# A change to a kernel

A Trainium2 kernel in raw Bass. Each change is traced through the code before it is run; then its result is given, and at the end why.

## The inputs

From the reference program:

~~~python
D_MODEL = 1024
BATCH = 1
SEQ = 2048
DEPTH = 1
DEC_BATCH = 8
DEC_SEQ = 1
PAST_LEN = 8192
PAGE_SIZE = 128
HEAD_DIM = 64
D_MIX = D_MODEL
A_HEADS = (D_MIX // 2) // HEAD_DIM
A_KV_HEADS = 1
B_HEADS = (D_MIX - A_HEADS * HEAD_DIM) // HEAD_DIM
B_KV_HEADS = 2
IDX_HEADS = 8
IDX_DIM = 64
TOPK_MAX = 256
ROPE_DIM = HEAD_DIM // 4
IDX_ROPE_DIM = IDX_DIM // 4
ROPE_THETA = 500000.0
N_META = 16
D_FF = ((8 * D_MODEL + 3 * 256 - 1) // (3 * 256)) * 256
Q_BLOCK = 128
LN_EPS = 1e-5
ALPHA = (2.0 * DEPTH) ** 0.25
BETA = (8.0 * DEPTH) ** -0.25
FORGET_BIAS_INIT = 3.0
FORGET_W_SCALE = 0.5
IN_SIZES = (A_HEADS * HEAD_DIM, A_KV_HEADS * HEAD_DIM, A_KV_HEADS * HEAD_DIM,
            IDX_HEADS * IDX_DIM, IDX_DIM, IDX_HEADS,
            B_HEADS * HEAD_DIM, B_KV_HEADS * HEAD_DIM, B_KV_HEADS * HEAD_DIM, B_HEADS)
N_IN = sum(IN_SIZES)
kernel_name = 'hybrid_dsa_fox_decode_step'
~~~

The reference program's inputs, by name, type and shape:

~~~text
x_prompt: float32 [1, 2048, 1024]
x_sample: float32 [8, 1, 1024]
cache_a_kv: float32 [1, 640, 128, 2, 1, 64]
cache_idx_k: float32 [1, 640, 128, 64]
cache_b_kv: float32 [1, 640, 128, 2, 2, 64]
cache_b_logf: float32 [1, 640, 128, 8]
page_table: int32 [8, 64]
meta: float32 [16, 1024]
ln_emb_g: float32 [1024]
ln_emb_b: float32 [1024]
w_in: float32 [1, 1024, 2000]
b_forget: float32 [1, 8]
w_o: float32 [1, 1024, 1024]
ln1_g: float32 [1, 1024]
ln1_b: float32 [1, 1024]
w_gate: float32 [1, 1024, 2816]
w_up: float32 [1, 1024, 2816]
w_down: float32 [1, 2816, 1024]
ln2_g: float32 [1, 1024]
ln2_b: float32 [1, 1024]
~~~

## The kernel

This version passes the check below. Parts that the changes do not touch are left out, as marked.

~~~python
from contextlib import ExitStack
import numpy as np
import concourse.bass as bass
from concourse import mybir
F32 = mybir.dt.float32
F32R = mybir.dt.float32r
I32 = mybir.dt.int32
ALU = mybir.AluOpType
ACT = mybir.ActivationFunctionType
AX = mybir.AxisListType
ds = bass.ds
P = 128
D = 1024
KD = D // P
N_META, SEQ, N_SAMPLE = 16, 2048, 8
TOTAL = N_META + SEQ
ALL = TOTAL + N_SAMPLE
TILES = -(-ALL // P)
ROWS = TILES * P
HD = 64
HEADS = 8
PAST, PAGE = 8192, 128
PAGES = PAST // PAGE
TOPK = 256
ROPE = 16
D_FF = 2816
EPS = 1e-5
ALPHA = 2.0 ** 0.25
QA, KA, VA, QI, KI, WI, QB, KB, VB, FL = 0, 512, 576, 640, 1152, 1216, 1224, 1736, 1864, 1992
# ... lines 30 to 36 stand in the diff
    eng.wait_ge(semaphore, value)
    if not isinstance(value, int):
        eng.nop(nofuse=True)
class Chain:
    def __init__(self, eng, sem):
        self.eng, self.sem, self.n, self.base = eng, sem, 0, 0
    def step(self, ins):
        ins.then_inc(self.sem, 1)
        self.n += 1
    def wait(self):
        self.eng.wait_ge(self.sem, self.base + self.n)
    def wait_alone(self):
        wait_alone(self.eng, self.sem, self.base + self.n)
    def start_loop(self, i, first, per):
        self.outer = self.n
        self.base = (i - first) * per
        self.n0 = self.n
    def end_loop(self, turns, per):
        assert self.n - self.n0 == per, (self.n - self.n0, per)
        self.base = 0
        self.n = self.n0 + turns * per
def layer_norm_stats(chain, x, stats, mv):
# ... lines 59 to 64 left out
def project(nc, X, RT, W_IN, LN_G, LN_B, BF, CONST, PN, QTA, QTB, KTD, HN, keep):
    ident, ones = keep["ident"], keep["ones"]
    with ExitStack() as ctx:
        def sb(name, shape, dt=F32):
            return ctx.enter_context(nc.sbuf_tensor(name, shape, dt))
        def sem(name):
            return ctx.enter_context(nc.semaphore(name))
# ... lines 72 to 86 left out
        q_aug = sb("q_aug", [P, HEADS, AUG])
        k_aug = sb("k_aug", [P, 2, AUG])
        qaiT = sb("qaiT", [P, 2, 4, P])
        qbT = sb("qbT", [AUG, 2, 4, P])
# ... lines 91 to 154 left out
            sp.dma_start(b_emb[:], LN_B.unsqueeze(0).to_broadcast([P, D])).then_inc(consts_here, 16)
            sp.dma_start(bf[:], BF.to_broadcast([P, HEADS])).then_inc(consts_here, 16)
            sp.dma_start(ident[:], CONST[0]).then_inc(consts_here, 16)
            sp.dma_start(tri[:], CONST[1]).then_inc(consts_here, 16)
            sp.dma_start(ones[:], CONST[2]).then_inc(consts_here, 16)
            def load_w(k):
                sp.dma_start(pn[k % 2][:], W_IN[k * P:(k + 1) * P, :]).then_inc(w_here[k % 2], 16)
            def load(t, p, i):
                if not (isinstance(t, int) and t < 2):
                    wait_alone(sp, x_free, t - 1)
                    wait_alone(sp, h_stored[p], 16 * i)
                sp.dma_start(x_in[p][:], X[ds(t * P, P), :]).then_inc(x_here[p], 16)
                sp.dma_start(rt[p][:], RT[ds(t * P, P), :]).then_inc(x_here[p], 16)
                if is_first(t):
                    for k in range(2):
                        load_w(k)
                elif isinstance(t, int) and t == 1:
                    for k in range(2, KD):
                        sp.wait_ge(w_low_done, k - 1)
                        load_w(k)
            tiles(sp, load)
        @block.gpsimd
# ... lines 177 to 183 stand in the diff
                pool.memset(q_aug[:, h, HD + h:HD + h + 1], 1.0).then_inc(pool_init, 1)
            def stage(t, p, i):
                wait_alone(pool, h_done, t + 1)
                pool.dma_start(HN[ds(t * P, P), :], x_in[p][:]).then_inc(h_stored[p], 16)
                wait_alone(pool, lf_done, t + 1)
                pool.dma_start(PN[ds(t * P, P), :], pn[p][:]).then_inc(pn_stored[p], 16)
                if not is_first(t):
                    wait_alone(pool, q_ps, t * 5)
                for c in range(2):
                    pool.tensor_copy(kdup[:, 0, c, :], pn[p][:, KA:KA + HD])
                    pool.tensor_copy(kdup[:, 1, c, :], pn[p][:, KI:KI + HD])
                pool.tensor_copy(q_aug[:, :, 0:HD], pn[p][:, QB:QB + 512].rearrange("p (h d) -> p h d", d=HD))
                pool.tensor_copy(k_aug[:, :, 0:HD],
                                 pn[p][:, KB:KB + 128].rearrange("p (h d) -> p h d", d=HD)).then_inc(kdup_done, 1)
                if not is_first(t):
                    store_q(t - 1)
            def store_q(t):
                wait_alone(pool, q_evac, 5 * (t + 1))
                pool.dma_start(QTA[ds(t * P, P), :], qaiT[:].rearrange("p a b c -> p (a b c)")).then_inc(q_stored, 16)
                pool.dma_start(QTB[ds(t * AUG, AUG), :], qbT[:].rearrange("p a b c -> p (a b c)")).then_inc(q_stored, 16)
                m, at = (N_META, 0) if is_first(t) else (P, t * P - (P - N_META))
                pool.dma_start(KTD[0:2, :, ds(at, m)].rearrange("a p n -> p a n"), kT[:, 0:2, 0:m]).then_inc(k_stored, 16)
                pool.dma_start(KTD[2:4, 0:AUG, ds(at, m)].rearrange("a p n -> p a n"), kT[0:AUG, 2:4, 0:m]).then_inc(k_stored, 16)
# ... lines 207 to 214 left out
        def _(pe):
# ... lines 216 to 224 left out
            def turn_q(t, p):
                pe.wait_ge(kdup_done, t + 1)
                pe.wait_ge(aug_done, t + 1)
                for b in range(5):
# ... lines 229 to 233 left out
                    for c in range(4):
# ... lines 235 to 240 left out
                        elif b == 2:
                            ins = pe.transpose(out[0:AUG, c, :], k_aug[:, c - 2, :], ident[:])
                        else:
                            ins = pe.transpose(out[0:AUG, c, :], q_aug[:, (b - 3) * 4 + c, :], ident[:])
# ... lines 245 to 283 left out
        def _(act):
            def tile(t, p, i):
# ... lines 286 to 301 left out
                act.activation(sp_l[:], sp_e[:], ACT.Ln, bias=ones[:, 0:1]).then_inc(spl_done, 1)
            def root(t):
                act.wait_ge(var_done, t + 1)
                act.activation(sd[:], mv[:, 1:2], ACT.Sqrt, bias=eps[:]).then_inc(sd_done, 1)
# ... lines 306 to 311 left out
            def copy_q(t):
                if not is_first(t):
                    act.wait_ge(q_stored, 32 * t)
                for b in (0, 1, 3, 4):
                    act.wait_ge(q_ps, t * 5 + b + 1)
                    out, rows = (qaiT[:, b], P) if b < 2 else (qbT[:, b - 3], AUG)
# ... lines 318 to 331 left out
        def _(v):
# ... lines 333 to 351 left out
            def augment(t):
                v.wait_ge(c_sum_ps, t + 1)
                v.wait_ge(kdup_done, t + 1)
                for g in range(2):
                    ch.step(v.tensor_scalar(k_aug[:, g, HD:HD + HEADS], c_ps, -8.0, None, ALU.mult))
                ch.step(v.tensor_scalar(q_aug[:, :, AUG - 1], c_ps, 8.0, None, ALU.mult))
# ... lines 358 to 394 left out
            def copy_k(t):
# ... lines 396 to 400 left out
                ch.step(v.tensor_copy(kT[0:AUG, 2:4], pQ[0:AUG, 0, 2 * P:4 * P].rearrange("p (a n) -> p a n", a=2)))
# ... lines 402 to 440 left out
SPAN = 1024
# ... lines 442 to 466 left out
def attend(nc, PN, QTA, QTB, KTD, MASK, MT, keep):
    ident = keep["ident"]
    LATE = 32
    with ExitStack() as ctx:
        def sb(name, shape, dt=F32):
            return ctx.enter_context(nc.sbuf_tensor("at_" + name, shape, dt))
        def sem(name):
            return ctx.enter_context(nc.semaphore(name))
# ... lines 475 to 484 left out
        qbT = sb("queries_b", [AUG, 2, 4, P])
        wi = [sb(f"wi{p}", [P, HEADS]) for p in range(2)]
        mask = sb("mask", [P, TOTAL])
        scores = [sb(f"scores{p}", [P, TOTAL]) for p in range(2)]
# ... lines 489 to 500 left out
        S = [ctx.enter_context(nc.psum_tensor(f"S{b}", [P, SPAN], F32)) for b in range(2)]
# ... lines 502 to 553 left out
        def _(sp):
# ... lines 555 to 560 left out
            def load_b(t):
                sp.dma_start(qbT[:].rearrange("p a b c -> p (a b c)"), QTB[ds((t + 1) * AUG, AUG), :]).then_inc(qb_here, 16)
# ... lines 563 to 583 left out
            for g in range(2):
                load_keys(sp, kbT[0:AUG, g], 2 + g, kb_here[0], 0, near)
# ... lines 586 to 590 left out
            with nc.allow_non_contiguous_dma(reason="rows of 256 and 512 bytes"):
# ... lines 592 to 601 left out
        def _(pool):
# ... lines 603 to 620 left out
            with nc.allow_non_contiguous_dma(reason="rows of 256 and 512 bytes"):
# ... lines 622 to 625 left out
            for g in range(2):
                load_keys(pool, kbT[0:AUG, g], 2 + g, kb_here[1], near, TOTAL)
# ... lines 628 to 639 left out
        def _(pe):
            state = dict(kind="ttr", run=0, group=0, tb=0, block=0, turned=[], ends=1)
            n = {k: Tally() for k in COUNTS}
            def unit(kind, n, matmuls):
# ... lines 644 to 647 left out
                    wait(pe, sems[state["before"]], n[state["before"]].at(state["run"] - 1))
                else:
                    wait(pe, sems[kind], n[kind].at(-1))
                out = S[n["full"].n % 2]
# ... lines 652 to 658 left out
            def logits_b(g, h, W, n):
                for c, w in spans(W):
                    unit("ttr", n, [(lo, min(512, w - lo), [(qbT[:, g, h, :], kbT[0:AUG, g, c + lo:c + min(w, lo + 512)])])
                                    for lo in range(0, w, 512)])
            def split_products(kind, q, high, low, W, n):
                for c, w in spans(W):
                    unit(kind, n, [(lo, min(512, w - lo), [(q, keys[:, c + lo:c + min(w, lo + 512)]) for keys in (high, low)])
                                   for lo in range(0, w, 512)])
            def turn(n, of):
                wait(pe, tr_copied, n["tr"].at(-state["ends"]))
                for h in range(4):
                    ins = pe.transpose(tr[state["tb"] % 2][:, h, :], of(h), ident[:])
# ... lines 671 to 689 left out
            def weigh(blocks, W, n, values):
                nb = W // P
                grp, bank = state["group"] % 2, state["group"] % 2
                for two in pairs(blocks):
                    if two[0] == 0:
# ... lines 695 to 700 left out
                    for kb in two:
# ... lines 702 to 704 left out
                    over = two[-1] == nb - 1
# ... lines 706 to 728 left out
            def values(g):
                return (lambda kb, keys: vb[0:keys, kb, g * HD:(g + 1) * HD]) if g < 2 else (lambda kb, keys: va[0:keys, kb, :])
# ... lines 731 to 762 left out
        def _(act):
            state = dict(group=0, tb=0)
            n = {k: Tally() for k in COUNTS}
            def softmax(W, n, h):
# ... lines 767 to 772 left out
                act.activation(row, row, ACT.Exp, bias=nmax[:, slot:slot + 1], scale=-1.0,
# ... lines 774 to 797 left out
            def relus(W, n):
                for c, w in spans(W):
# ... lines 800 to 803 left out
                    act.activation(relu[:, b, 0:w], S[b][:, 0:w], ACT.Relu, scale=HD ** -0.5 * HEADS ** -0.5).then_inc(relu_done, 1)
# ... lines 805 to 827 left out
        def _(v):
            state = dict(group=0, out=0)
            n = {k: Tally() for k in COUNTS}
            def logits(W, n, bias, h, read):
# ... lines 832 to 835 left out
                for k, (c, w) in enumerate(spans(W)):
# ... lines 837 to 841 left out
                    v.tensor_tensor_reduce(probs[:, grp, h, c:c + w], S[b][:, 0:w], bias[:, c:c + w], -HD ** -0.5,
# ... lines 843 to 858 left out
            def index_scores(t):
# ... lines 860 to 862 left out
                for h in range(HEADS):
                    for c, w in spans(width(t)):
# ... lines 865 to 870 left out
                        v.scalar_tensor_tensor(out=scores[t % 2][:, c:c + w], in0=relu[:, b, 0:w], scalar=wi[t % 2][:, h:h + 1],
                                               in1=(scores[t % 2] if h else mask_of(t))[:, c:c + w], op0=ALU.mult, op1=ALU.add)\
# ... lines 873 to 879 left out
            def search(t, steps):
                W = width(t)
                for step in steps:
                    if step == 0:
                        chained(n, v.memset(cand[:], 0))
                    chained(n, count_at_least(v, ties[:, 0:W], scores[t % 2][:, 0:W], cand[:], count[:]))
# ... lines 886 to 897 left out
            def tile(t):
# ... lines 899 to 901 left out
                bias = mask_of(t)
                for g in range(4):
                    if g == 2 and t >= FIRST_TOPK:
                        bias = scores[t % 2]
                        for ins in choose(v, bias[:, 0:W], ties[:, 0:W], cand[:], count[:], NEG):
                            chained(n, ins)
                        if t == FIRST_TOPK:
                            chained(n, v.tensor_tensor(bias[:, 0:W], bias[:, 0:W], mask_of(t), ALU.min))
                        if has_next_scores(t):
                            index_scores(t + 1)
                    for h in range(4):
# ... lines 913 to 919 left out
                        logits(W, n, bias, h, turned(t, g - 2) if t > 0 or g >= 2 else 0)
# ... lines 921 to 932 left out
def mix_out(nc, MT, HN, W_O, LN_G, LN_B, H1T, keep):
    ident = keep["ident"]
    with ExitStack() as ctx:
        def sb(name, shape, dt=F32):
            return ctx.enter_context(nc.sbuf_tensor(name, shape, dt))
        def sem(name):
            return ctx.enter_context(nc.semaphore(name))
# ... lines 940 to 1047 left out
        def _(act):
# ... lines 1049 to 1059 left out
            def tile(t, p, i, ln):
# ... lines 1061 to 1063 left out
                act.activation(sd[:], mv[:, 1:2], ACT.Sqrt, bias=eps[:]).then_inc(sd_done, 1)
# ... lines 1065 to 1109 left out
def feed_forward(nc, H1T, W_GATE, W_UP, W_DOWN, LN_G, LN_B, Y, keep):
    ident = keep["ident"]
    with ExitStack() as ctx:
        def sb(name, shape, dt=F32):
            return ctx.enter_context(nc.sbuf_tensor("ff_" + name, shape, dt))
        def sem(name):
            return ctx.enter_context(nc.semaphore("ff_" + name))
# ... lines 1117 to 1272 left out
        def _(act):
# ... lines 1274 to 1297 left out
            def rows(g, r, half, m, n):
# ... lines 1299 to 1301 left out
                act.activation(sd[0:m], mv[0:m, 1:2], ACT.Sqrt, bias=eps[0:m]).then_inc(sd_done, 1)
# ... lines 1303 to 1361 left out
NB = N_SAMPLE
RUN_I, RUN_A, RUN_B = 16, 8, 4
QUARTER = NB * 1024
SPLIT = 16
SPLIT_W = PAST // SPLIT + 1
NEW = SPLIT * SPLIT_W - 1
# ... lines 1368 to 1370 left out
def decode(nc, PN, PAGES, CACHE_A, CACHE_I, CACHE_B, CACHE_LF, CONST, PMOD, EXPAND, OWN, SEQS, SC, MT, keep):
    ident, ones = keep["ident"], keep["ones"]
    with ExitStack() as ctx:
        def sb(name, shape, dt=F32):
            return ctx.enter_context(nc.sbuf_tensor("de_" + name, shape, dt))
        def sem(name):
            return ctx.enter_context(nc.semaphore("de_" + name))
        after = sb("after", [P, P])
        same = sb("same", [P, P])
        sooner = sb("sooner", [P, P])
        expand = sb("expand", [NB, 2, P])
# ... lines 1382 to 1393 left out
        w_sel = sb("w_sel", [P, 2, NB])
        work = sb("work", [P, SPLIT * SPLIT_W])
        scores = work[0:NB]
        spread = sb("spread", [P, SPLIT_W])
        chosen = sb("chosen", [P, SPLIT_W])
        ties = sb("ties", [P, SPLIT_W])
# ... lines 1400 to 1404 left out
        lf = sb("lf", [P, 4, NB, RUN_B * HEADS])
        suffix = sb("suffix", [P, RUN_B, NB * HEADS])
        lf_all = sb("lf_all", [P, NB * HEADS])
        lf_later = sb("lf_later", [P, NB * HEADS])
        bias = sb("bias", [P, RUN_B, NB, 32])
        kT = sb("kT", [P, 8, 512])
        relu = sb("relu", [P, 2, 2, 512])
        relu_new = sb("relu_new", [P, 2])
        m_now = sb("m_now", [P, 2])
        neg_m = sb("neg_m", [P, 2])
        fall = sb("fall", [P, 2])
        shrink = sb("shrink", [P, 2])
        den_now = sb("den_now", [P, 2])
        m_old = {k: sb(f"m_old_{k}", [P, 2]) for k in "ba"}
        den = {k: sb(f"den_{k}", [P, 2]) for k in "ba"}
        o = {k: sb(f"o_{k}", [P, 2, w]) for k, w in (("b", P), ("a", HD))}
        sampT = work[:, 0:8 * P].rearrange("p (c n) -> p c n", c=8)
        relu_all = relu[:].rearrange("p a b c -> p (a b c)")
        keys_all = kT[:].rearrange("p a b -> p (a b)")
        new = relu_all[0:NB, 0:N_IN]
        prob = relu_all[:, 0:1024].rearrange("p (u n) -> p u n", u=2)
        pT = relu_all[:, 1024:1536].rearrange("p (a u r j h) -> p a u r j h", a=2, u=2, r=4, j=4)
# ... lines 1427 to 1432 stand in the diff
        S = ctx.enter_context(nc.psum_tensor("de_S", [P, 4, 512], F32))
        tr = ctx.enter_context(nc.psum_tensor("de_tr", [P, 2, 512], F32))
        po = ctx.enter_context(nc.psum_tensor("de_po", [P, 512], F32))
        pw = ctx.enter_context(nc.psum_tensor("de_pw", [P, 512], F32))
# ... lines 1437 to 1443 stand in the diff
        new_copied = sem("new_copied")
        v_new_ps = sem("v_new_ps")
        dots_ps = sem("dots_ps")
        relu_new_done = sem("relu_new_done")
        state_set = sem("state_set")
        i_here = [sem(f"i_here{p}") for p in range(4)]
        b_here = [sem(f"b_here{p}") for p in range(4)]
        a_here = [sem(f"a_here{p}") for p in range(4)]
        tr_full = sem("tr_full")
        tr_copied = sem("tr_copied")
        tr_copied_v = sem("tr_copied_v")
        i_qk = sem("i_qk")
        i_relu = sem("i_relu")
        i_w = sem("i_w")
        i_scored = sem("i_scored")
# ... lines 1459 to 1465 stand in the diff
        exp_done = sem("exp_done")
        pv_done = sem("pv_done")
        upd = sem("upd")
        o_done = sem("o_done")
        topk_step = sem("topk_step")
        total_ps = sem("total_ps")
        moved = sem("moved")
        last = sem("last")
        last_ps = sem("last_ps")
        sampled = sem("sampled")
        stored = sem("stored")
        GROUPS_I = 16
        STEPS = 32
        ADD_UPS = BITS + 2
        def of_group(G):
            return G // 4, G // 2 % 2, G % 2
        def kind(n):
            return "b" if n < 16 else "a"
        def unit_i(G, j):
            return 1 + 4 * G + j
        def unit_k(n, u, j):
            return 1 + 4 * GROUPS_I + (8 * n + (2 * (n - 1) if n else 0)) + 4 * u + j
        def unit_p(n, u):
            return unit_k(n + 1, 0, 0) + 8 + u if n + 1 < STEPS else unit_k(n, 0, 0) + 10 + u
        def count_copies():
# ... lines 1491 to 1493 left out
            for n in range(STEPS + 1):
                for j in range(4 if n < STEPS else 0):
# ... lines 1496 to 1513 left out
        @block.sync
        def _(sp):
            sp.dma_start(pages, PAGES).then_inc(const_here, 16)
            sp.dma_start(pmod[:], PMOD).then_inc(const_here, 16)
            sp.dma_start(new, PN[SROW:SROW + NB, :]).then_inc(const_here, 16)
            sp.dma_start(own[:], OWN).then_inc(const_here, 16)
            sp.dma_start(expand[:], EXPAND).then_inc(const_here, 16)
            sp.dma_start(after[:], CONST[3]).then_inc(const_here, 16)
            sp.dma_start(same[:], SEQS[0]).then_inc(const_here, 16)
            sp.dma_start(sooner[:], SEQS[1]).then_inc(const_here, 16)
            sp.wait_ge(i_scored, GROUPS_I + 1)
            sp.dma_start(SC, scores).then_inc(moved, 16)
            sp.wait_ge(moved, 16)
            sp.dma_start(spread[:], SC.rearrange("b (c n) -> (b c) n", n=SPLIT_W)).then_inc(moved, 16)
            sp.wait_ge(topk_step, 3 * BITS + 8)
            sp.dma_start(SC.rearrange("b (c n) -> (b c) n", n=SPLIT_W), chosen[:]).then_inc(moved, 16)
            sp.wait_ge(moved, 48)
            sp.dma_start(scores, SC).then_inc(moved, 16)
            sp.wait_ge(sampled, 6)
            sp.dma_start(MT[0:P, :], work[:, 0:8 * P]).then_inc(stored, 16)
            sp.wait_ge(stored, 16)
# ... lines 1535 to 1543 stand in the diff
            for c in range(4):
# ... lines 1545 to 1552 stand in the diff
                    pool.wait_ge(tr_full, unit_i(4 * s + 3, 3) + 1)
                else:
                    pool.wait_ge(pv_done, s - 3)
# ... lines 1556 to 1566 stand in the diff
                if unit > 1:
                    copied(pe, unit - 2)
                for r in range(count):
                    ins = pe.transpose(tr[0:rows, unit % 2, r * P:(r + 1) * P], of(r), ident[:])
                ins.then_inc(tr_full, 1)
            pe.wait_ge(const_here, 8 * 16)
            pe.wait_ge(staged, 6)
            small = ident[0:NB, 0:NB]
            for h in range(HEADS):
                at = slice(h * NB, (h + 1) * NB)
                pe.transpose(tr[:, 0, 0:64][:, at], st_i[:, h].rearrange("p e d -> p (e d)"), small)
                pe.transpose(tr[:, 0, 64:128][:, at], st_b[:, h].rearrange("p e d -> p (e d)"), small)
                pe.transpose(tr[0:HD, 0, 128:192][:, at], new[:, QA + h * HD:QA + (h + 1) * HD], small)
            pe.transpose(tr[0:HD, 0, 192:200], new[:, KI:KI + HD], small)
            pe.transpose(tr[0:HD, 0, 200:208], new[:, KA:KA + HD], small)
            pe.transpose(tr[:, 0, 208:216], new[:, KB:KB + P], small)
            pe.transpose(tr[:, 0, 216:224], st_w.rearrange("p j h -> p (j h)"), small).then_inc(tr_full, 1)
            for u in range(2):
                pe.matmul(po[:, u * P:(u + 1) * P], expand[:, u, :], new[:, VB:VB + P], start=True, stop=True)
            for u in range(2):
                ins = pe.matmul(po[:, 256 + u * HD:256 + (u + 1) * HD], expand[:, u, :], new[:, VA:VA + HD], start=True, stop=True)
            ins.then_inc(v_new_ps, 1)
# ... lines 1589 to 1598 left out
            for u in range(2):
                ins = pe.matmul(new_ps[0:NB, 6:7], w_sel[:, u, :], relu_new[:, u:u + 1], start=(u == 0), stop=(u == 1))
            ins.then_inc(dots_ps, 1)
            def turn_i(G):
                c, hf, u = of_group(G)
                if G % 4 == 0:
                    pe.wait_ge(i_here[c], 16 * NB)
                for j in range(4):
                    keys = kv[:, c, 4 * u + j, 512 * hf:512 * (hf + 1)]
                    turn(unit_i(G, j), 4, lambda r: keys[:, r * P:(r + 1) * P])
            def products_i(G):
                c, hf, u = of_group(G)
# ... lines 1611 to 1613 left out
                for j in range(4):
                    for g in range(2):
                        half = slice(g * HD, (g + 1) * HD)
                        ins = pe.matmul(S[32 * j:32 * j + HEADS, 2 * (G % 2) + g, :], q_i[half, 4 * u + j, :],
                                        kT[half, 4 * (G % 2) + j, :], start=True, stop=True)
                ins.then_inc(i_qk, 1)
            def weigh_i(G):
# ... lines 1621 to 1625 left out
                for g in range(2):
                    ins = pe.matmul((po if g == 0 else pw)[0:NB, :], w_sel[:, u, :], relu[:, G % 2, g, :], start=(u == 0), stop=(u == 1))
                ins.then_inc(i_w, 1)
            for G in range(GROUPS_I + 2):
                if G < GROUPS_I:
                    turn_i(G)
                if 1 <= G <= GROUPS_I:
                    products_i(G - 1)
                if G >= 2:
                    weigh_i(G - 2)
            def add_up(k):
                pe.wait_ge(topk_step, counted(k))
                pe.matmul(total, (sooner if k == BITS + 1 else same)[:], count[:], start=True, stop=True).then_inc(total_ps, 1)
            def open_b(n):
                pe.wait_ge(lf_step, 4 * (n + 1))
                if n == 0:
                    pe.wait_ge(i_scored, GROUPS_I + 1)
                pe.matmul(later_ps, after[:], lf_all[:], start=True, stop=False)
                pe.matmul(later_ps, ones[:], lf_later[:], start=False, stop=True).then_inc(later_done, 1)
                pe.wait_ge(bias_done, n + 1)
                if n < 2:
                    pe.wait_ge(i_relu, GROUPS_I)
                else:
                    pe.wait_ge(exp_done, n - 1)
                for u in range(2):
# ... lines 1651 to 1659 stand in the diff
                    for u in range(2):
                        pe.matmul(new_ps[:, 4 + u:5 + u], expand[:, u, :], scores[:, NEW:NEW + 1], start=True, stop=False)
                        for j in range(4):
                            b = 4 * u + j
# ... lines 1664 to 1673 stand in the diff
                    pe.wait_ge(b_here[at], 16 * 2 * NB * (n // 4 + 1))
                else:
                    c = (n - 16) // 2
                    at, off, step, w = c % 4, 512 * (n % 2), P, HD
                    pe.wait_ge(a_here[at], 16 * NB * (c // 4 + 1))
                for j in range(4):
                    keys = kv[:, at, 4 * u + j, :]
                    turn(unit_k(n, u, j), 4, lambda r: keys[:, off + r * step:off + r * step + w], w)
            def products(n, u):
                copied(pe, unit_k(n, u, 3))
                q, rows = (q_b, P) if kind(n) == "b" else (q_a, HD)
                for j in range(4):
                    ins = pe.matmul(S[32 * j:32 * j + HEADS, 2 * (n % 2) + u, :], q[:, 4 * u + j, :], kT[0:rows, 4 * u + j, :],
                                    start=False, stop=True)
                if u == 1:
                    ins.then_inc(qk, 1)
            def turn_p(n):
                pe.wait_ge(exp_done, n + 1)
                for u in range(2):
                    turn(unit_p(n, u), 4, lambda r: prob[:, u, r * P:(r + 1) * P])
            def weigh(n):
                if kind(n) == "b":
# ... lines 1696 to 1713 left out
            for n in range(STEPS):
                sums = slots(n)
                if n + 1 < STEPS:
                    front(n + 1)
                for k in sums[0:1]:
                    add_up(k)
                if n + 1 < STEPS:
                    products(n + 1, 0)
                turn_p(n)
                if n + 1 < STEPS:
                    products(n + 1, 1)
                for k in sums[1:2]:
                    add_up(k)
                weigh(n)
                for k in sums[2:3]:
                    add_up(k)
            pe.wait_ge(last, 6)
            copied(pe, unit_p(STEPS - 1, 1))
            for x in range(6):
                pe.transpose(tr[:, x // 3, (x % 3) * P:(x % 3 + 1) * P], twice[:, x].rearrange("p e d -> p (e d)"), ident[:])\
                    .then_inc(last_ps, 1)
        @block.scalar
        def _(act):
            def copy_keys(unit, slot, rows):
# ... lines 1738 to 1744 stand in the diff
            act.activation(q_b[:], heads(64, P), ACT.Copy, scale=HD ** -0.5).then_inc(new_copied, 1)
            act.activation(q_a[:], heads(128, HD), ACT.Copy, scale=HD ** -0.5).then_inc(new_copied, 1)
            act.activation(kn_i[:], tr[0:HD, 0, 192:200], ACT.Copy).then_inc(new_copied, 1)
            act.activation(kn_a[:], tr[0:HD, 0, 200:208], ACT.Copy).then_inc(new_copied, 1)
            act.activation(kn_b[:], tr[:, 0, 208:216], ACT.Copy).then_inc(new_copied, 1)
            for u in range(2):
                act.activation(w_sel[:, u, 4 * u:4 * u + 4], tr[:, 0, 216 + 4 * u:220 + 4 * u], ACT.Copy).then_inc(new_copied, 1)
            act.wait_ge(new_copied, 8)
            act.sem_inc(tr_copied, 1)
            act.wait_ge(dots_ps, 1)
            act.activation(relu_new[:], new_ps[:, 0:2], ACT.Relu, scale=HD ** -0.5 * HEADS ** -0.5).then_inc(relu_new_done, 1)
            def relu_i(G):
                act.wait_ge(i_qk, G + 1)
                if G >= 2:
                    act.wait_ge(i_w, G - 1)
                act.activation(relu[:, G % 2], S[:, 2 * (G % 2):2 * (G % 2) + 2, :], ACT.Relu, scale=HD ** -0.5 * HEADS ** -0.5)\
                    .then_inc(i_relu, 1)
            for G in range(GROUPS_I + 1):
                if G < GROUPS_I:
                    for j in range(4):
                        copy_keys(unit_i(G, j), 4 * (G % 2) + j, P)
# ... lines 1766 to 1770 left out
            def exps(n):
# ... lines 1772 to 1776 left out
                for u in range(2):
                    ins = act.activation(prob[:, u, :], S[:, 2 * (n % 2) + u, :], ACT.Exp, bias=neg_m[:, u:u + 1],
# ... lines 1779 to 1788 left out
            copy_all(0)
            for n in range(STEPS):
                if n + 1 < STEPS:
                    copy_all(n + 1)
                exps(n)
                copy_p(n)
            act.wait_ge(cleared, 7)
            for x in range(6):
                act.wait_ge(last_ps, 3 if x < 3 else 6)
                g, u = (None, x) if x < 2 else divmod(x - 2, 2)
                first, count_h, c0 = (0, HEADS, 0) if g is None else (4 * g, 4, 4 + 2 * g)
                got = tr[:, x // 3, (x % 3) * P:(x % 3 + 1) * P].rearrange("p (j h) -> p h j", j=4)
                for e in range(2):
                    rows = slice(e * HD, (e + 1) * HD)
                    ins = act.activation(sampT[rows, c0:c0 + count_h // 2, N_META + 4 * u:N_META + 4 * u + 4],
                                         got[rows, first + e:first + count_h:2, :], ACT.Copy)
                ins.then_inc(sampled, 1)
        @block.vector
        def _(v):
            v.memset(S[:], 0.0).then_inc(cleared, 1)
            v.memset(pw[:], 0.0).then_inc(cleared, 1)
            v.wait_ge(const_here, 8 * 16)
# ... lines 1811 to 1817 stand in the diff
                v.tensor_copy(st_i[:, :, e, :], of_i).then_inc(staged, 1)
                v.tensor_copy(st_b[:, 4 * e:4 * e + 4, e, :], of_b[:, 4 * e:4 * e + 4, :]).then_inc(staged, 1)
            v.tensor_tensor(st_w[:, :, 0:HEADS], new[:, WI:WI + HEADS].unsqueeze(1).to_broadcast([NB, 4, HEADS]),
                            own[:].unsqueeze(2).to_broadcast([NB, 4, HEADS]), ALU.mult).then_inc(staged, 1)
            v.tensor_tensor(lf_later[0:NB].rearrange("p (b h) -> p b h", b=NB),
                            new[:, FL:FL + HEADS].unsqueeze(1).to_broadcast([NB, NB, HEADS]),
                            ident[0:NB, 0:NB].unsqueeze(2).to_broadcast([NB, NB, HEADS]), ALU.mult).then_inc(staged, 1)
            v.memset(work[:], 0.0).then_inc(cleared, 1)
            v.wait_ge(cleared, 3)
            v.memset(scores, NEG).then_inc(cleared, 1)
            for k in "ba":
                v.memset(den[k][:], 1.0).then_inc(cleared, 1)
            v.wait_ge(v_new_ps, 1)
            v.tensor_copy(o["b"][:], po[:, 0:256].rearrange("p (u n) -> p u n", u=2)).then_inc(state_set, 1)
            v.tensor_copy(o["a"][:], po[:, 256:384].rearrange("p (u n) -> p u n", u=2)).then_inc(state_set, 1)
            v.wait_ge(dots_ps, 1)
            v.wait_ge(relu_new_done, 1)
            v.tensor_copy(m_old["b"][:], new_ps[:, 2:4]).then_inc(state_set, 1)
            v.wait_ge(dots_ps, 2)
            v.wait_ge(cleared, 6)
            v.tensor_copy(scores[:, NEW:NEW + 1], new_ps[0:NB, 6:7]).then_inc(i_scored, 1)
            for G in range(1, GROUPS_I, 2):
                c, hf, _ = of_group(G)
                v.wait_ge(i_w, G + 1)
                to = scores[:, 4 * c * SPLIT_W:(4 * c + 4) * SPLIT_W].rearrange("b (c n) -> b c n", n=SPLIT_W)[:, :, 0:SPLIT_W - 1]
                to = to.rearrange("b c (p r g) -> b c p r g", r=8, g=2)
                for g in range(2):
                    for r in range(4):
                        ins = v.tensor_copy(to[:, :, :, 4 * hf + r, g],
                                            (po if g == 0 else pw)[0:NB, r * P:(r + 1) * P].rearrange("b (c p) -> b c p", c=4))
                    ins.then_inc(i_scored, 1)
            def sum_lf(n):
                at = n % 4
                mine = lf[:, at].rearrange("p b (r h) -> p r b h", r=RUN_B)
                def part(r):
                    return suffix[:, r, :].rearrange("p (b h) -> p b h", b=NB)
                v.wait_ge(b_here[at], 16 * 2 * NB * (n // 4 + 1))
                if n:
                    v.wait_ge(later_done, n)
                    v.wait_ge(bias_done, n)
                v.tensor_copy(part(2), mine[:, 3]).then_inc(lf_step, 1)
                v.wait_ge(lf_step, 4 * n + 1)
                v.tensor_tensor(part(1), part(2), mine[:, 2], ALU.add).then_inc(lf_step, 1)
                v.wait_ge(lf_step, 4 * n + 2)
                v.tensor_tensor(part(0), part(1), mine[:, 1], ALU.add).then_inc(lf_step, 1)
                if n:
                    v.tensor_tensor(lf_later[:], lf_later[:], lf_all[:], ALU.add).then_inc(upd, 1)
                    v.wait_ge(upd, upd_before(n) + 1)
                v.wait_ge(lf_step, 4 * n + 3)
                v.tensor_tensor(lf_all[:].rearrange("p (b h) -> p b h", b=NB), part(0), mine[:, 0], ALU.add).then_inc(lf_step, 1)
# ... lines 1868 to 1876 stand in the diff
                                ALU.add).then_inc(bias_done, 1)
            def upd_before(n):
                return max(0, n - 1) + 2 * max(0, n - 1)
            def peak(n):
                k = kind(n)
                if n == 16:
                    v.wait_ge(dots_ps, 3)
                    v.tensor_copy(m_old["a"][:], new_ps[:, 4:6]).then_inc(state_set, 1)
                    v.wait_ge(state_set, 4)
                v.wait_ge(qk, n + 1)
                v.reduce_max(m_now[:], S[:, 2 * (n % 2):2 * (n % 2) + 2, :], AX.X).then_inc(m_step, 1)
                v.wait_ge(m_step, 4 * n + 1)
                if n:
                    v.wait_ge(m_done, n)
                v.tensor_tensor(m_now[:], m_now[:], m_old[k][:], ALU.max).then_inc(m_step, 1)
                v.wait_ge(m_step, 4 * n + 2)
                if n:
                    v.wait_ge(exp_done, n)
                v.tensor_tensor(fall[:], m_old[k][:], m_now[:], ALU.subtract).then_inc(m_step, 1)
                v.tensor_scalar(neg_m[:], m_now[:], -1.0, None, ALU.mult).then_inc(m_step, 1)
                v.wait_ge(m_step, 4 * n + 4)
                v.tensor_copy(m_old[k][:], m_now[:]).then_inc(m_done, 1)
# ... lines 1899 to 1914 left out
            def counts(k):
                if k < BITS:
                    if k == 0:
                        v.wait_ge(moved, 32)
# ... lines 1919 to 1956 left out
            for n in range(STEPS):
# ... lines 1958 to 1964 left out
                if n + 1 < STEPS:
# ... lines 1966 to 1980 left out
            v.wait_ge(o_done, STEPS)
            for u in range(2):
                for g, k in ((None, "a"), (0, "b"), (1, "b")):
                    x = u if g is None else 2 + 2 * g + u
                    of = o[k][:, u, (g or 0) * HD:((g or 0) + 1) * HD]
                    v.tensor_scalar(twice[:, x], of.unsqueeze(1).to_broadcast([P, 2, HD]), den[k][:, u:u + 1], None, ALU.mult)\
                        .then_inc(last, 1)
def build_program(nc, a, o):
# ... lines 1989 to 1992 left out
    QTB = scratch("QTB", [TILES * AUG, 8 * P])
# ... lines 1994 to 1996 left out
    SC = scratch("SC", [NB, SPLIT * SPLIT_W])
    PN, Y = o["PN"], o["Y"]
    with ExitStack() as consts:
# ... lines 2000 to 2005 left out
        decode(nc, PN, a["pages"], a["cache_a"], a["cache_i"], a["cache_b"], a["cache_lf"], a["matrices"], a["pmod"],
               a["expand"], a["own"], a["sequences"], SC, MT, keep)
        mix_out(nc, MT, HN, a["w_o"], a["ln1_g"], a["ln1_b"], H1T, keep)
        feed_forward(nc, H1T, a["w_gate"], a["w_up"], a["w_down"], a["ln2_g"], a["ln2_b"], Y, keep)
def shape_constants():
# ... lines 2011 to 2019 left out
    expand = np.zeros((NB, 2, P), np.float32)
    for b in range(NB):
        expand[b, b // 4, 32 * (b % 4):32 * (b % 4) + HEADS] = 1.0
# ... lines 2023 to 2025 left out
    return dict(
# ... lines 2027 to 2029 left out
        pmod=np.stack([np.arange(P) % (PAGE // run) for run in (RUN_B, RUN_A, RUN_I)], 1).astype(np.float32),
        expand=expand,
# ... lines 2032 to 2034 left out
def pages_by_partition(table):
    def of(run):
        a_page = PAGE // run
        return np.repeat(table.reshape(NB, -1, P // a_page).transpose(2, 0, 1).reshape(P // a_page, -1), a_page, axis=0)
    return np.ascontiguousarray(np.concatenate([of(RUN_B), of(RUN_A), of(RUN_I)], 1))
def kernel(x_prompt, x_sample, cache_a_kv, cache_idx_k, cache_b_kv, cache_b_logf, page_table, meta, ln_emb_g, ln_emb_b,
# ... lines 2041 to 2046 left out
    arrays = dict(
        x_rows=np.concatenate([arr(meta), arr(x_sample)[:, 0], pad, arr(x_prompt)[0]], 0),
        cache_a=arr(cache_a_kv).reshape(-1, RUN_A * 2 * HD), cache_i=arr(cache_idx_k).reshape(-1, RUN_I * HD),
        cache_b=arr(cache_b_kv).reshape(-1, RUN_B * 4 * HD), cache_lf=arr(cache_b_logf).reshape(-1, RUN_B * HEADS),
# ... lines 2051 to 2055 left out
    ins = {n[3:]: nc.dram_tensor(n, x.shape, mybir.dt.from_np(x.dtype), kind="ExternalInput").ap() for n, x in arrays.items()}
# ... lines 2057 to 2068 left out
~~~

## The check

Each version is built for the chip and then run in the instruction-level simulator with its race detector on. The run must end, and the outputs must be finite and agree with the reference within bounds. A version can fail by a data race, a semaphore race, a deadlock, NaN or inf, wrong values, a read of memory that it has not written, or a refusal by the build. The simulator fills memory that was never written with NaN and refuses most reads of bytes that still belong to an earlier tile. The race detector takes semaphore waits and drains, with what follows from them, as order. Queue order serves between TensorE's matmuls and transposes, except in the row-tile case below; on another engine it does not order a compute instruction's write after an earlier compute instruction's read, whatever the distance. It also counts as data races, when nothing orders them, two engines on one PSUM bank and 32-partition quadrant, reads included; two matmuls from different row tiles of one tiling mode into one bank and quadrant; and two Pool instructions in which different Q7 cores both read or both write the same 16 partitions, the cores being counted from each operand's start partition. A wait on an engine's compute instruction covers its earlier compute instructions. Most reads of SBUF or PSUM bytes last written under another tensor's name are refused, padding included.

## Change 1, to the kernel above

~~~diff
--- before.py
+++ after.py
@@ -30,7 +30,7 @@
 N_IN = 2000
 PROJ_CHUNKS = 4
 PROJ_W = N_IN // PROJ_CHUNKS
-AUG = HD + HEADS + 1
+AUG = HD + HEADS + HEADS
 NEG = float(np.float32(-3.0e38))
 TAKEN = float(np.float32(-3.3e38))
 def wait_alone(eng, semaphore, value):
@@ -177,7 +177,7 @@
         def _(pool):
             pool.memset(eps[:], EPS)
             pool.memset(lf_sum[:], 0.0)
-            pool.memset(k_aug[:, :, AUG - 1:AUG], 1.0)
+            pool.memset(k_aug[:, :, HD + HEADS:AUG], 1.0)
             pool.memset(q_aug[:, :, HD:AUG], 0.0).then_inc(pool_init, 1)
             pool.wait_ge(pool_init, 1)
             for h in range(HEADS):
@@ -1427,6 +1427,8 @@
         twice = keys_all[:, 0:6 * P].rearrange("p (x e d) -> p x e d", x=6, e=2)
         pages = keys_all[:, 3072:3072 + NB * 28].bitcast(I32)
         flat = keys_all[0:NB]
+        masks = [of[0:NB].rearrange(how)[:, k * 512:(k + 1) * 512]
+                 for of, how in ((lf, "p a b n -> p (a b n)"), (bias, "p r b n -> p (r b n)")) for k in range(2)]
         st_i = flat[:, 0:1024].rearrange("p (h e d) -> p h e d", h=HEADS, e=2)
         st_b = flat[:, 1024:2048].rearrange("p (h e d) -> p h e d", h=HEADS, e=2)
         st_w = flat[:, 2048:2048 + P].rearrange("p (j h) -> p j h", j=4)
@@ -1437,7 +1439,7 @@
         total, later_ps, new_ps = pw[:, 0:1], pw[:, 64:128], pw[:, 256:264]
         const_here = sem("const_here")
         runs_done = sem("runs_done")
-        zeroed = sem("zeroed")
+        laid_out = sem("laid_out")
         staged = sem("staged")
         cleared = sem("cleared")
         new_ps_done = sem("new_ps_done")
@@ -1459,7 +1461,7 @@
         lf_step = sem("lf_step")
         later_done = sem("later_done")
         bias_done = sem("bias_done")
-        bias_used = sem("bias_used")
+        opened = sem("opened")
         qk = sem("qk")
         m_step = sem("m_step")
         m_done = sem("m_done")
@@ -1535,9 +1537,9 @@
             sp.wait_ge(moved, 64)
         @block.gpsimd
         def _(pool):
-            pool.memset(flat[:, 1024:2048 + P], 0.0).then_inc(zeroed, 1)
-            pool.memset(w_sel[:], 0.0).then_inc(zeroed, 1)
-            pool.memset(lf_later[:], 0.0).then_inc(zeroed, 1)
+            pool.memset(flat[:, 1024:2048 + P], 0.0).then_inc(laid_out, 1)
+            pool.memset(w_sel[:], 0.0).then_inc(laid_out, 1)
+            pool.memset(lf_later[:], 0.0).then_inc(laid_out, 1)
             def gather(to, rows, at, signal):
                 pool.indirect_dma_start(to, None, rows, bass.IndirectOffsetOnAxis(ap=at, axis=0)).then_inc(signal, 16)
             pool.wait_ge(runs_done, 3)
@@ -1545,8 +1547,8 @@
                 for b in range(NB):
                     gather(kv[:, c, b, :], CACHE_I, runs_i[:, b, c:c + 1], i_here[c])
                 if c == 0:
-                    pool.memset(bias[:], 0.0).then_inc(zeroed, 1)
-                    pool.memset(suffix[:, RUN_B - 1, :], 0.0).then_inc(zeroed, 1)
+                    pool.memset(bias[:], 0.0).then_inc(laid_out, 1)
+                    pool.memset(suffix[:, RUN_B - 1, :], 0.0).then_inc(laid_out, 1)
             for s in range(16):
                 at = s % 4
                 if s < 4:
@@ -1556,11 +1558,27 @@
                 for b in range(NB):
                     gather(kv[:, at, b, :], CACHE_B, runs_b[:, b, 15 - s:16 - s], b_here[at])
                     gather(lf[:, at, b, :], CACHE_LF, runs_b[:, b, 15 - s:16 - s], b_here[at])
+            def make_mask(n):
+                c, hf, k = (n - 16) // 2, n % 2, n - 16
+                if k == 0:
+                    pool.wait_ge(moved, 64)
+                    pool.wait_ge(lf_step, 4 * 16)
+                    pool.wait_ge(opened, 16)
+                if k >= 4:
+                    pool.wait_ge(opened, 16 + k - 3)
+                two = scores[:, 2 * c * SPLIT_W:(2 * c + 2) * SPLIT_W].rearrange("b (c n) -> b c n", n=SPLIT_W)[:, :, 0:SPLIT_W - 1]
+                keys = two.rearrange("b c (p r) -> b r c p", r=RUN_A)[:, 4 * hf:4 * hf + 4]
+                pool.wait_ge(laid_out, 5 + k)
+                pool.tensor_copy(masks[k % 4].rearrange("b (r c p) -> b r c p", r=4, c=2), keys).then_inc(laid_out, 1)
             for c in range(8):
                 at = c % 4
+                for n in (16, 17, 18, 19) if c == 3 else (2 * c + 10, 2 * c + 11) if c > 4 else ():
+                    make_mask(n)
                 pool.wait_ge(pv_done, 13 + c if c < 4 else 16 + 2 * (c - 3))
                 for b in range(NB):
                     gather(kv[:, at, b, :], CACHE_A, runs_a[:, b, c:c + 1], a_here[at])
+            for n in range(26, STEPS):
+                make_mask(n)
         @block.tensor
         def _(pe):
             def turn(unit, count, of, rows=P):
@@ -1651,9 +1669,8 @@
                     for r in range(RUN_B):
                         heads = bias[:, r, 4 * u:4 * u + 4, :].rearrange("p j h -> p (j h)")
                         ins = pe.matmul(S[:, 2 * (n % 2) + u, r * P:(r + 1) * P], heads, ident[:], start=(r == 0), stop=False)
-                ins.then_inc(bias_used, 1)
+                ins.then_inc(opened, 1)
             def open_a(n):
-                c, hf = (n - 16) // 2, n % 2
                 pe.wait_ge(moved, 64)
                 pe.wait_ge(exp_done, n - 1)
                 if n == 16:
@@ -1664,10 +1681,10 @@
                             ins = pe.matmul(new_ps[32 * j:32 * j + HEADS, 4 + u:5 + u], q_a[:, b, :], kn_a[:, b:b + 1],
                                             start=False, stop=True)
                     ins.then_inc(dots_ps, 1)
-                two = scores[:, 2 * c * SPLIT_W:(2 * c + 2) * SPLIT_W].rearrange("b (c n) -> b c n", n=SPLIT_W)[:, :, 0:SPLIT_W - 1]
-                keys = two.rearrange("b c (p r) -> b r c p", r=RUN_A)[:, 4 * hf:4 * hf + 4]
+                pe.wait_ge(laid_out, 5 + n - 16 + 1)
                 for u in range(2):
-                    pe.matmul(S[:, 2 * (n % 2) + u, :], expand[:, u, :], keys, start=True, stop=False)
+                    ins = pe.matmul(S[:, 2 * (n % 2) + u, :], expand[:, u, :], masks[(n - 16) % 4], start=True, stop=False)
+                ins.then_inc(opened, 1)
             def turn_k(n, u):
                 if kind(n) == "b":
                     at, off, step, w = n % 4, 0, 256, P
@@ -1738,7 +1755,7 @@
                 act.wait_ge(tr_full, unit + 1)
                 act.activation(kT[0:rows, slot, :], tr[0:rows, unit % 2, :], ACT.Copy).then_inc(tr_copied, 1)
             act.wait_ge(tr_full, 1)
-            act.wait_ge(zeroed, 3)
+            act.wait_ge(laid_out, 3)
             def heads(at, rows):
                 return tr[0:rows, 0, at:at + 64].rearrange("p (h b) -> p b h", h=HEADS)
             act.activation(q_i[:], heads(0, P), ACT.Copy).then_inc(new_copied, 1)
@@ -1811,7 +1828,7 @@
             for k, (at, n, units) in enumerate(((0, 16, PAGE // RUN_B), (NB * 16, 8, PAGE // RUN_A), (NB * 24, 4, PAGE // RUN_I))):
                 cols = slice(at, at + NB * n)
                 v.tensor_scalar(runs[:, cols], pages[:, cols], float(units), pmod[:, k:k + 1], ALU.mult, ALU.add).then_inc(runs_done, 1)
-            v.wait_ge(zeroed, 3)
+            v.wait_ge(laid_out, 3)
             of_i = new[:, QI:QI + 512].rearrange("p (h d) -> p h d", d=HD)
             of_b = new[:, QB:QB + 512].rearrange("p (h d) -> p h d", d=HD)
             for e in range(2):
@@ -1868,9 +1885,9 @@
             def make_bias(n):
                 v.wait_ge(later_done, n + 1)
                 if n == 0:
-                    v.wait_ge(zeroed, 5)
+                    v.wait_ge(laid_out, 5)
                 else:
-                    v.wait_ge(bias_used, n)
+                    v.wait_ge(opened, n)
                 v.wait_ge(lf_step, 4 * (n + 1))
                 v.tensor_tensor(bias[:, :, :, 0:HEADS], suffix[:].rearrange("p r (b h) -> p r b h", b=NB),
                                 later_ps.rearrange("p (b h) -> p b h", b=NB).unsqueeze(1).to_broadcast([P, RUN_B, NB, HEADS]),
~~~

### Trace

1. The hunks in order.
 - `AUG` goes from 73 to 80. It sizes `q_aug`, `k_aug`, `qbT`, `QTB` and the `0:AUG` row slices.
 - The ones memset of `k_aug` covers columns `HD + HEADS:AUG`, which is 72..79.
 - `masks` is new: four [8, 512] views, two on `lf` and two on `bias`.
 - `zeroed` becomes `laid_out`, and `bias_used` becomes `opened`.
 - Pool's five early memsets signal `laid_out`.
 - `make_mask(n)` is new on Pool: it copies from `scores` into `masks[k % 4]`. The calls sit in the A gather loop and after it.
 - `open_b` signals `opened`. `open_a` waits on `laid_out`, multiplies by `masks` and signals `opened`.
 - The ACT wait and the Vector waits are renamed.

2. AUG: what does the wider dot product hold? `k_aug` columns 0..63 come from the Pool copy, 64..71 from `v.tensor_scalar(k_aug[:, g, HD:HD + HEADS], ...)`, and 72..79 from the memset to 1.0. In `q_aug`, columns 64..79 are zeroed. Column 64+h is then set to 1 for head h, at most column 71. Column `AUG - 1` = 79 gets 8·c. Columns 72..78 contribute 0·1, and column 79 contributes 8c·1, as column 72 did before. Every transposed column is written, so the product is the same sum.

3. AUG: order. The `q_aug` memset raises `pool_init`, which Pool waits on before the per-head ones. Vector's `augment` waits `kdup_done`, a later Pool instruction that covers the memsets, before it writes column 79. PE waits `kdup_done` and `aug_done`. Closed by `v.wait_ge(kdup_done, t + 1)`.

4. AUG: shapes. The stores write `QTB[ds(t * AUG, AUG)]` and `KTD[2:4, 0:AUG, ...]`. The loads read `QTB[ds((t + 1) * AUG, AUG)]` and write `kbT[0:AUG, g]`. `QTB` is `[TILES * AUG, 8 * P]`. All follow the constant and stay within 128 partitions. The bodies of `load_keys` and the declaration of `kbT` are left out, but the calls pass the sliced destination. Growth is 224 bytes in `q_aug` and 56 in `k_aug` per partition, too small to sum.

5. Mask views. `lf` is 4·8·32 = 1024 floats per partition, and so is `bias`. The slices at 0 and 512 give exactly four disjoint 512-float blocks on partitions 0..7. They are views of the original tensors, so the bytes keep the names `lf` and `bias`.

6. Is the mask copy legal and equal? `two` is [8, 2, 512]. With r = 8 it becomes b, r, c, p with p = 64, and the slice leaves 4·2·64 = 512 elements. The input has steps 1, 513 and 8 over three free dimensions; the output is contiguous in (r c p). The old moving operand had the same order. Both operands are fp32 in SBUF, which GpSimd can reach, and both start at partition 0, so core 0 serves both sides. The matmul has contraction 8 and 512 columns, one PSUM bank, as the Trainium skill's PSUM page requires. Legal and equal in value.

7. Can mask 0 or 1 overwrite `lf` too soon? `lf` is read by `sum_lf`, whose last read on step 15 is the instruction raising `lf_step` to 4·15+4 = 64. `make_mask(16)` waits `lf_step` 64. Vector had waited the full `b_here` counts before those reads, so the gathers into `lf` are also ordered before the copy. Closed by `pool.wait_ge(lf_step, 4 * 16)`.

8. Can mask 2 or 3 overwrite `bias` too soon? `open_b` runs for n = 0..15, one increment each on its last matmul. `opened` 16 therefore means that the last read of `bias` is finished. Vector's write of `bias` for n = 15 precedes it through `bias_done`. Pool's own memset of `bias` is ordered by `laid_out` 5. Closed by `pool.wait_ge(opened, 16)`.

9. Is `scores` ready, and does anything rewrite it under the Pool reads? `moved` 64 is four serial DMAs, the last being `sp.dma_start(scores, SC)`. The later writer is ACT into `sampT`, which overlays `work`. It waits `last_ps`, raised by PE transposes after `open_a(31)`, which waited `laid_out` 5+15+1 = 21. That count needs all 16 copies complete, so the ACT writes come after every read.

10. Counts on `laid_out`. Five memsets, then copy k waits 5+k and brings the count to 6+k. `open_a(16+k)` waits 6+k: 6 for n = 16, 14 for n = 24, 21 for n = 31. The earlier waits for 3 and 5 are met by memsets alone, since copy 0 itself waits for 5. Every increment is by Pool, each copy waiting for the previous one. No foreign increment can meet a wait.

11. Slot reuse. Copy k ≥ 4 overwrites the block read by `open_a(12 + k)`, which brings `opened` to 17+(k−4) = 13+k. The wait is 16+k−3 = 13+k. For k = 4 that is 17, for k = 10 it is 23, for k = 15 it is 28. Exact, with the increment on the second of the two reading matmuls. `opened` is raised only by PE; Vector's `make_bias(n)` wait for n ≤ 15 still means `open_b(n − 1)`.

12. Does Pool's interleaving close a cycle? The loop makes masks 16..19 at c = 3, none at c = 4, 20/21 at c = 5, 22/23 at c = 6, 24/25 at c = 7, then 26..31: all sixteen.
 - Start: c = 2 waits `pv_done` 15, which follows from `weigh(14)`. The masks 16..19 come next, before `pv_done` 16. PE iteration 15 meets `open_a(16)` in `front(16)` before `weigh(15)`, and needs only mask 16. `opened` 16 came from `front(15)` in iteration 14.
 - The wait on `moved` 64 is one that `open_a(16)` also makes, ahead of step 15's weighing, so it cannot depend on that weighing.

13. The middle and the end of the same walk.
 - c = 4 waits `pv_done` 18, `weigh(17)`, which needs mask 18: made.
 - c = 5 makes 20 and 21 on `opened` 17 and 18, then waits `pv_done` 20, `weigh(19)`, after `front(20)`, mask 20: made.
 - c = 6 makes 22, 23 on `opened` 19 and 20, then waits `pv_done` 22, needing mask 22: made.
 - c = 7 makes 24, 25 on 21 and 22, then waits 24. `front(24)` needs mask 24 and gather c = 4, both issued.
 - The tail: mask 26 waits `opened` 23, from `open_a(22)`, already past; mask 31 waits 28, from `open_a(27)`, which needs mask 27 only.
 No wait depends on a later Pool instruction. The place of the A gathers still leaves them ahead: c = 7 serves steps 30 and 31.

14. Removed pieces. `c, hf` leave `open_a`; its whole body is printed with the hunk and uses neither any more. The printed uses of `zeroed` and `bias_used` are all renamed. PE still waits `moved` 64 for its own read of `scores[:, NEW:NEW + 1]`. `S` still waits `exp_done`, and accumulation flags are unchanged, `start=True` on the mask and `start=False` in `products`.

15. Weighing. No step ends in a fault. The riskiest new access is Pool's overwrite of `lf` and `bias` as mask storage; `lf_step` 64 and `opened` 16 close it, and `pool.wait_ge(opened, 16 + k - 3)` closes the reuse. The remaining doubt is unseen lines around `front`, `load_keys` and `kbT`. The forecast is a pass.

Verdict before the run: it passes the check (chance of passing: 88 in 100).

### Result

The version passed the check. It also gave the right result on a Trainium2 chip.

## Why change 1 passed

A near version deadlocked:

~~~text
DeadlockException: Deadlock detected!
simulate(): machine quiescent with 23 timeline(s) still parked — deadlock:
  core 0 I-18329: parked on SemWait { wait: SyncWait { sync_type: semaphore, id: 209, ant_name: Some("de_sampled"), wait_mode: sem_ge_imm, wait_value: Some(6), wait_reg: None }, receive_overhead_ns: 0 }
  core 0 I-19297: parked on SemWait { wait: SyncWait { sync_type: semaphore, id: 201, ant_name: Some("de_pv_done"), wait_mode: sem_ge_imm, wait_value: Some(16), wait_reg: None }, receive_overhead_ns: 8 }
[cut]
~~~

From that version to this one (the hunks that bear on the fault; 8 others are left out):

~~~diff
--- before.py
+++ after.py
@@ -1566,17 +1564,15 @@
                     pool.wait_ge(moved, 64)
                     pool.wait_ge(lf_step, 4 * 16)
-                    pool.wait_ge(bias_used, 16)
+                    pool.wait_ge(opened, 16)
                 if k >= 4:
-                    pool.wait_ge(mask_used, k - 3)
+                    pool.wait_ge(opened, 16 + k - 3)
                 two = scores[:, 2 * c * SPLIT_W:(2 * c + 2) * SPLIT_W].rearrange("b (c n) -> b c n", n=SPLIT_W)[:, :, 0:SPLIT_W - 1]
                 keys = two.rearrange("b c (p r) -> b r c p", r=RUN_A)[:, 4 * hf:4 * hf + 4]
-                if k:
-                    pool.wait_ge(mask_made, k)
-                pool.tensor_copy(masks[k % 4].rearrange("b (r c p) -> b r c p", r=4, c=2), keys).then_inc(mask_made, 1)
+                pool.wait_ge(laid_out, 5 + k)
+                pool.tensor_copy(masks[k % 4].rearrange("b (r c p) -> b r c p", r=4, c=2), keys).then_inc(laid_out, 1)
             for c in range(8):
                 at = c % 4
-                if c >= 4:
-                    for n in (16, 17, 18, 19) if c == 4 else (2 * c + 10, 2 * c + 11):
-                        make_mask(n)
+                for n in (16, 17, 18, 19) if c == 3 else (2 * c + 10, 2 * c + 11) if c > 4 else ():
+                    make_mask(n)
                 pool.wait_ge(pv_done, 13 + c if c < 4 else 16 + 2 * (c - 3))
                 for b in range(NB):
@@ -1686,8 +1682,8 @@
                                             start=False, stop=True)
                     ins.then_inc(dots_ps, 1)
-                pe.wait_ge(mask_made, n - 16 + 1)
+                pe.wait_ge(laid_out, 5 + n - 16 + 1)
                 for u in range(2):
                     ins = pe.matmul(S[:, 2 * (n % 2) + u, :], expand[:, u, :], masks[(n - 16) % 4], start=True, stop=False)
-                ins.then_inc(mask_used, 1)
+                ins.then_inc(opened, 1)
             def turn_k(n, u):
                 if kind(n) == "b":
~~~

The change was easiest to break in where Pool makes the first masks. PE's iteration 15 runs `front(n + 1)` before `weigh(n)`. `open_a(16)` needs `pe.wait_ge(laid_out, 5 + n - 16 + 1)`, count 6, raised by Pool's first mask copy. Pool at `c == 3` waits `pv_done` for 13 + 3 = 16, which `weigh(15)` raises. So mask 16 must come before that wait. The line `for n in (16, 17, 18, 19) if c == 3 else ...` ahead of `pool.wait_ge(pv_done, ...)` does this.

The near version made masks 16 to 19 only under `c == 4`, after the `c == 3` wait. PE then waited `mask_made` 1, Pool waited `pv_done` 16, and each needed the other. The message shows I-19297 parked on `de_pv_done` at 16, likely Pool's `c == 3` wait, and I-18329 on `de_sampled` at 6, which fits Sync's wait downstream. PE's own entry is cut.

The semaphore merges keep the same thresholds: `opened` 16 + k − 3 replaces `mask_used` k − 3 after sixteen `open_b` increments, and `laid_out` 5 + k replaces `mask_made` k after five memsets. The deciding rule comes from the code: each engine runs its waits in order.

The trace in hindsight. The forecast was right. Step 12 decided it: masks 16 to 19 come before `pv_done` 16, while `open_a(16)` precedes `weigh(15)`. Recounted, step 13 holds too: the A gathers wait 18, 20, 22 and 24, and the masks they need are already made; mask 31 waits `opened` 28, raised by `open_a(27)`. Steps 10 and 11 recount to 6, 14 and 21, and to 17, 23 and 28. Step 9 is incomplete: ACT waits `cleared` 7 and only six clears are printed, so the left-out lines hold a seventh clear, which may write `work` too, and the step did not weigh it.

Steps 12 and 13 rest on two left-out bodies: `front` calling `open_a`, and `weigh` raising `pv_done`. Step 4 leaned on the unseen `load_keys` and `kbT`. The pass settles those doubts for this version, on the simulator and in the reported chip result.

To carry over. When work that a consumer waits for is placed in another engine's loop of waits, check that each item is issued before any wait there whose signal comes after that consumer, especially at the first trip of the new phase.
